# A change to a kernel

A Trainium2 kernel in Tile. Each change is traced through the code before it is run; then its result is given, and at the end why.

## The inputs

From the reference program:

~~~python
D_MODEL = 1024
BATCH = 1
SEQ = 256
DEPTH = 1
MOBA_HEADS = 8
MOBA_HEAD_DIM = 64
MOBA_WIDTH = MOBA_HEADS * MOBA_HEAD_DIM
MOBA_ROT_DIM = MOBA_HEAD_DIM // 4
MOBA_BLOCK = 256
MOBA_TOPK = 3
MOBA_Q_CHUNK = 128
MLA_HEADS = 8
MLA_NOPE = 64
MLA_ROPE = 32
MLA_V = 64
MLA_Q_LORA = 384
MLA_KV_LORA = 256
MLA_WIDTH = MLA_HEADS * MLA_V
MLA_Q_BLOCK = 128
ROPE_THETA = 500000.0
D_FF = 4 * D_MODEL
EPS = 1e-6
IN_WIDTH = 3 * MOBA_WIDTH + MLA_Q_LORA + MLA_KV_LORA + MLA_ROPE + 2 * D_MODEL
DEPTH_2 = 2
N_MIXERS = 2
HG_HEADS = 8
HG_DK = D_MODEL // HG_HEADS
HG_DV = D_MODEL // HG_HEADS
HG_KDIM = HG_HEADS * HG_DK
HG_VDIM = HG_HEADS * HG_DV
HG_CHUNK = 64
N_HGRN = (DEPTH_2 + 1) // 2
LRU_WIDTH = D_MODEL
LRU_BLOCKS = 4
LRU_BW = LRU_WIDTH // LRU_BLOCKS
CONV_WIDTH = 4
LRU_C = 8.0
N_LRU = DEPTH_2 // 2
D_FF_2 = ((8 * D_MODEL // 3 + 255) // 256) * 256
_drawn_inputs = setup_inputs
def setup_inputs(seed=0):
    out = dict(first_inputs(seed))
    for name, value in second_inputs(seed + 1).items():
        if name != "x":
            out[name + "_2"] = value
    return out
def setup_inputs(seed=0):
    import zlib
    import numpy as np
    out = dict(_drawn_inputs(seed))
    spreads = {}
    factors = {'b_gate': 8.0,
     'norm_mix_2': 3.044,
     'norm_ffn_2': 4.676,
     'norm_final_2': 8.176,
     'hgrn_lb_2': 8.0,
     'hgrn_norm_2': 7.107,
     'lru_conv_b_2': 14.922,
     'lru_ba_2': 64.0,
     'lru_bx_2': 64.0}
    for name, (base, spread) in spreads.items():
        noise = np.random.default_rng([zlib.crc32(name.encode()), seed]).standard_normal(out[name].shape)
        drawn = base * np.exp(spread * noise) if base else spread * noise
        out[name] = __import__('jax').numpy.asarray(drawn.astype(out[name].dtype))
    for name, factor in factors.items():
        out[name] = (out[name] * factor).astype(out[name].dtype)
    return out
~~~

## The kernel

This version passes the check below. Parts that the changes do not touch are left out, as marked.

~~~python
import math
from contextlib import ExitStack
import concourse.bass as bass
import concourse.tile as tile
from concourse import mybir
from concourse._compat import with_exitstack
import concourse._compat as _compat
def _warn_once_fixed(msg, *args, **kwargs):
    kwargs.pop("level", None)
    pass
_compat.warn_once_per_call_stack = _warn_once_fixed
_compat.log.warn_once_per_call_stack = _warn_once_fixed
try:
    import concourse.bass as _b
    _b.log.warn_once_per_call_stack = _warn_once_fixed
except Exception:
    pass
F32 = mybir.dt.float32
F32R = mybir.dt.float32r
BF16 = mybir.dt.bfloat16
I32 = mybir.dt.int32
U8 = mybir.dt.uint8
AF = mybir.ActivationFunctionType
ALU = mybir.AluOpType
AX = mybir.AxisListType
P = 128
D = 1024
S = 256
NF = 22
EPS = 1e-6
NEG = -1.0e30
LEVELS = (1, 2, 4, 8, 16, 32, 64)
C_ID, C_CAUSAL, C_LEVEL = 0, 128, 256
C_FREQ = C_LEVEL + 64 * len(LEVELS)
C_SIGN = C_FREQ + 48
C_END = C_SIGN + 48
# ... lines 37 to 39 left out
def tile_two_blocks(ctx: ExitStack, tc: tile.TileContext, io: dict, out: bass.AP):
    nc = tc.nc
    te, act, dve, pool, sp = nc.tensor, nc.scalar, nc.vector, nc.gpsimd, nc.sync
    cst = ctx.enter_context(tc.tile_pool(name="cst", bufs=1))
    wst = ctx.enter_context(tc.tile_pool(name="wst", bufs=3))
    whp = ctx.enter_context(tc.tile_pool(name="whp", bufs=4))
    wlp = ctx.enter_context(tc.tile_pool(name="wlp", bufs=4))
    big = ctx.enter_context(tc.tile_pool(name="big", bufs=23))
    mid = ctx.enter_context(tc.tile_pool(name="mid", bufs=5))
    rows = ctx.enter_context(tc.tile_pool(name="rows", bufs=2))
    sml = ctx.enter_context(tc.tile_pool(name="sml", bufs=8))
    psum = ctx.enter_context(tc.tile_pool(name="psum", bufs=1, space=bass.MemoryType.PSUM))
    serial = [0]
    def _n(p):
        serial[0] += 1
        return f"{p}{serial[0]}"
    def slot(shape, dt=F32):
        return big.tile(shape, dt, name=_n("b"), tag="b")
    def half(shape, dt=F32):
        return mid.tile(shape, dt, name=_n("m"), tag="m")
    def small(shape, dt=F32):
        return sml.tile(shape, dt, name=_n("s"), tag="s")
    def bank(shape, tag, bufs):
        return psum.tile(shape, F32, name=_n("p"), tag=tag, bufs=bufs)
    def pmm(shape):
        return bank(shape, "mm", 4)
    def paux(shape):
        return bank(shape, "aux", 2)
    def ptp(shape):
        return bank(shape, "tp", 2)
    con = cst.tile([P, C_END], F32, name="con")
    vec = cst.tile([P, V_END], F32, name="vec")
    pos_i = cst.tile([P, 2], I32, name="pos_i")
    ident = con[:, C_ID:C_ID + P]
    def row(name, n=D, off=0):
        r = rows.tile([P, n], F32, name=_n("r"), tag="r")
        a = io[name]
        sp.dma_start(r, bass.AP(tensor=a.tensor, offset=a.offset + off, ap=[[0, P], [1, n]]))
        return r
    x = []
    for t in range(2):
        xt = slot([P, D])
        sp.dma_start(xt, io["x"][t])
        x.append(xt)
    sp.dma_start(con, io["con"])
    g_mix = row("g_pre_mix")
    sp.dma_start(pos_i, io["pos"])
    sp.dma_start(vec, io["vec"])
    neg_half = cst.tile([P, 8], F32, name="neg_half")
    dve.memset(neg_half, -0.5)
    half_pi = cst.tile([P, 1], F32, name="half_pi")
    dve.memset(half_pi, math.pi / 2)
    ident_b = cst.tile([P, P], BF16, name="ident_b")
    dve.tensor_copy(ident_b, ident)
    causal_b = cst.tile([P, P], BF16, name="causal_b")
    dve.tensor_copy(causal_b, con[:, C_CAUSAL:C_CAUSAL + P])
    lmask = cst.tile([P, 64 * len(LEVELS)], U8, name="lmask")
    dve.tensor_copy(lmask, con[:, C_LEVEL:C_LEVEL + 64 * len(LEVELS)])
    dmask = cst.tile([P, P], U8, name="dmask")
    dve.tensor_copy(dmask, ident)
    def weights(name, i):
        a = io[name]
        n = a.shape[2]
        st = wst.tile([P, n], F32, name=_n("w"), tag="w")
        sp.dma_start(st, a[i])
        hi = whp.tile([P, n], F32R, name=_n("wh"), tag="wh")
        lo = wlp.tile([P, n], F32R, name=_n("wl"), tag="wl")
        h = n // 2
        for p in range(2):
            s = slice(p * h, (p + 1) * h)
            act.activation(hi[:, s], st[:, s], AF.Copy)
            dve.tensor_tensor(lo[:, s], st[:, s], hi[:, s].bitcast(F32), op=ALU.subtract)
        return hi, lo
    class Split:
        def __init__(self, nk, per=4):
            self.per = per
            self.parts = [(slot([P, min(per, nk - k), S], F32R), slot([P, min(per, nk - k), S], F32R))
                          for k in range(0, nk, per)]
        def h(self, k, c=slice(0, S)):
            return self.parts[k // self.per][0][:, k % self.per, c]
        def l(self, k, c=slice(0, S)):
            return self.parts[k // self.per][1][:, k % self.per, c]
        def write(self, k0, n, src, c=slice(0, S)):
            hi, lo = self.parts[k0 // self.per]
            k = k0 % self.per
            h = hi[:, k:k + n, c]
            act.activation(h, src, AF.Copy)
            dve.tensor_tensor(lo[:, k:k + n, c], src, h.bitcast(F32), op=ALU.subtract)
    def three(o, sh, sl, mh, ml, start, stop):
        te.matmul(o, sh, mh, start=start, stop=False)
        te.matmul(o, sh, ml, start=False, stop=False)
        te.matmul(o, sl, mh, start=False, stop=stop)
    def tok(t):
        return slice(t * P, (t + 1) * P)
    def gemm_tok(X, name, c0, nk, n, kpc):
        ps = [pmm([P, n]) for _ in range(2)]
        for c in range(nk // kpc):
            hi, lo = weights(name, c0 + c)
            hv = hi.rearrange("p (k n) -> p k n", n=n)
            lv = lo.rearrange("p (k n) -> p k n", n=n)
            for t in range(2):
                for kk in range(kpc):
                    k = c * kpc + kk
                    three(ps[t], X.h(k, tok(t)), X.l(k, tok(t)), hv[:, kk], lv[:, kk], k == 0, k == nk - 1)
        return ps
    def gemm_feat(X, name, c, nk=8, ps=None):
        hi, lo = weights(name, c)
        ps = ps if ps is not None else pmm([P, 2, S])
        hv = hi.rearrange("p (m k n) -> p m k n", m=2, k=nk)
        lv = lo.rearrange("p (m k n) -> p m k n", m=2, k=nk)
        for m in range(2):
            for k in range(nk):
                te.matmul(ps[:, m], hv[:, m, k], X.h(k), start=k == 0, stop=False)
                te.matmul(ps[:, m], hv[:, m, k], X.l(k), start=False, stop=False)
                te.matmul(ps[:, m], lv[:, m, k], X.h(k), start=False, stop=k == nk - 1)
        return ps
    class Outer:
        def __init__(self, name, nk):
            self.name, self.nk, self.k = name, nk, 0
            self.ps = None
        def add(self, c, ops):
            if self.ps is None:
                self.ps = [[pmm([P, 512]) for _ in range(2)] for _ in range(2)]
            hi, lo = weights(self.name, c)
            hv = hi.rearrange("p (k n) -> p k n", k=2)
            lv = lo.rearrange("p (k n) -> p k n", k=2)
            for t in range(2):
                for kk in range(2):
                    k = 2 * c + kk
                    xh, xl = ops[kk]
                    f, e = k == 0, k == self.nk - 1
                    o = self.ps[t]
                    ns = [slice(0, 512), slice(512, 1024)]
                    for n in range(2):
                        te.matmul(o[n], xh[:, tok(t)], hv[:, kk, ns[n]], start=f, stop=False)
                    for n in range(2):
                        te.matmul(o[n], xh[:, tok(t)], lv[:, kk, ns[n]], start=False, stop=False)
                    for n in range(2):
                        te.matmul(o[n], xl[:, tok(t)], hv[:, kk, ns[n]], start=False, stop=e)
    def rstd_of(ms, n):
        r = small([P, n])
        pool.tensor_scalar(r, ms, EPS, None, op0=ALU.add)
        pool.tensor_tensor(r, r, neg_half[:, :n], op=ALU.pow)
        return r
    def rstd_row(src, width):
        srcs = src if isinstance(src, list) else [src]
        ms = small([P, len(srcs)])
        for i, s in enumerate(srcs):
            junk = half(list(s.shape)) if s.shape[-1] <= 512 else slot(list(s.shape))
            act.activation(junk, s, AF.Square, scale=1.0 / math.sqrt(width), accum_out=ms[:, i:i + 1])
        if len(srcs) == 1:
            return rstd_of(ms, 1)
        m2 = small([P, 1])
        pool.tensor_tensor(m2, ms[:, 0:1], ms[:, 1:2], op=ALU.add)
        return rstd_of(m2, 1)
    def transpose_in(X, src, nk, t, k0=0):
        for g in range(0, nk, 4):
            n = min(4, nk - g)
            pt = ptp([P, n, P])
            for i in range(n):
                te.transpose(pt[:, i], src[:, (g + i) * P:(g + i + 1) * P], ident)
            X.write(k0 + g, n, pt, tok(t))
    def norm_feat(x, g):
        X = Split(8)
        for t in range(2):
            r = rstd_row(x[t], D)
            xn = slot([P, D])
            dve.scalar_tensor_tensor(xn, x[t], r, g, op0=ALU.mult, op1=ALU.mult)
            transpose_in(X, xn, 8, t)
        return X
    def add_normed(x, ps, g):
        xo = []
        for t in range(2):
            r = rstd_row(ps[t], D)
            o = slot([P, D])
            for n in range(2):
                s = slice(n * 512, (n + 1) * 512)
                dve.scalar_tensor_tensor(o[:, s], ps[t][n], r, g[:, s], op0=ALU.mult, op1=ALU.mult)
                pool.tensor_tensor(o[:, s], o[:, s], x[t][:, s], op=ALU.add)
            xo.append(o)
        return xo
    def add_plain(x, ps):
        xo = []
        for t in range(2):
            o = slot([P, D])
            for n in range(2):
                s = slice(n * 512, (n + 1) * 512)
                dve.tensor_tensor(o[:, s], ps[t][n], x[t][:, s], op=ALU.add)
            xo.append(o)
        return xo
    h = norm_feat(x, g_mix)
    pos_f = cst.tile([P, 2], F32, name="pos_f")
# ... lines 232 to 235 left out
    MAGIC = 1.5 * 2 ** 23
    ang = cst.tile([P, 2, 48], F32, name="ang")
    k1 = cst.tile([P, 2, 48], F32, name="k1")
    k2 = cst.tile([P, 2, 48], F32, name="k2")
# ... lines 240 to 252 left out
    sin_t = cst.tile([P, 2, 48], F32, name="sin_t")
    cos_t = cst.tile([P, 2, 48], F32, name="cos_t")
# ... lines 255 to 258 left out
    lbs = cst.tile([P, 8], F32, name="lbs")
    oml = cst.tile([P, 8], F32, name="oml")
    sp8 = cst.tile([P, 3, 8], F32, name="sp8")
    def small_tables():
# ... lines 263 to 288 left out
        for i, f in enumerate((-8.0, -16.0, 8.0)):
            dve.tensor_scalar(sp8[:, i], q, f, None, op0=ALU.mult)
    def rope(dst, src, nh, r, t):
        o = 0 if r == 16 else 16
        hf = r // 2
        c = cos_t[:, t, o:o + r][:, None].to_broadcast([P, nh, r])
        s0 = sin_t[:, t, o:o + hf][:, None].to_broadcast([P, nh, hf])
        s1 = sin_t[:, t, o + hf:o + r][:, None].to_broadcast([P, nh, hf])
        a, b = half([P, nh, r]), half([P, nh, r])
        pool.tensor_tensor(a, src, c, op=ALU.mult)
        pool.tensor_tensor(b[:, :, :hf], src[:, :, hf:], s0, op=ALU.mult)
        pool.tensor_tensor(b[:, :, hf:], src[:, :, :hf], s1, op=ALU.mult)
        if dst.shape[1] != nh:
            n = dst.shape[1]
            pool.tensor_tensor(dst, a.to_broadcast([P, n, r]), b.to_broadcast([P, n, r]), op=ALU.add)
        else:
            pool.tensor_tensor(dst, a, b, op=ALU.add)
    gq = row("g_q_norm", 384)
    gkv = row("g_kv_norm", 256)
    ps_q = gemm_tok(h, "w_cq", 0, 8, 384, 4)
    ps_kv = gemm_tok(h, "w_ckv", 0, 8, 288, 4)
    kr = []
    cqT, ckvT = Split(3), Split(2)
    kcat = [[slot([P, D])[:, :768].rearrange("p (h d) -> p h d", d=96) for _ in range(2)] for _ in range(1)][0]
    for t in range(2):
        r = rstd_row(ps_q[t], 384)
        cn = half([P, 384])
        dve.scalar_tensor_tensor(cn, ps_q[t], r, gq, op0=ALU.mult, op1=ALU.mult)
# ... lines 317 to 324 left out
    def qkv(i, ropes):
        ps = gemm_tok(h, "w_qkv", 2 * i, 8, 512, 4)
        o = slot([P, 2, 512])
        for t in range(2):
            act.activation(o[:, t], ps[t], AF.Copy)
            if ropes:
                v = o[:, t].rearrange("p (h d) -> p h d", d=64)[:, :, :16]
                rope(v, v, 8, 16, t)
        return o
    def moba_t(o):
        T = slot([P, 4, S])
        for t in range(2):
            pt = ptp([P, 4, P])
            for j in range(4):
                te.transpose(pt[:, j], o[:, t, j * P:(j + 1) * P], ident)
            dve.tensor_copy(T[:, :, tok(t)], pt)
        return T
    q_a = qkv(0, True)
    k_a = qkv(1, True)
    QT = moba_t(q_a)
    KT = moba_t(k_a)
# ... lines 346 to 348 left out
        ps = gemm_tok(cqT, "w_uq", n, 3, 384, 3)
        for t in range(2):
            act.activation(qb[t][:, 4 * n:4 * n + 4], ps[t].rearrange("p (h d) -> p h d", d=96), AF.Copy)
    for t in range(2):
        rope(qb[t][:, :, 64:96], qb[t][:, :, 64:96], 8, 32, t)
    v_b = slot([P, 2, 512])
    ukh, ukl = weights("w_ukv", 0)
    for n in range(2):
        for t in range(2):
            ps = pmm([P, 512])
            for k in range(2):
                c = slice((2 * n + k) * 512, (2 * n + k + 1) * 512)
                three(ps, ckvT.h(k, tok(t)), ckvT.l(k, tok(t)), ukh[:, c], ukl[:, c], k == 0, k == 1)
            kv = ps.rearrange("p (h d) -> p h d", d=128)
            act.activation(kcat[t][:, 4 * n:4 * n + 4, :64], kv[:, :, :64], AF.Copy)
            dve.tensor_copy(v_b[:, t, n * 256:(n + 1) * 256].rearrange("p (h d) -> p h d", d=64), kv[:, :, 64:])
    def mla_t(o):
        T = [slot([P, 4, S]) for _ in range(2)]
        for g in range(2):
            for t in range(2):
                pt = ptp([P, 4, P])
                for j in range(4):
                    te.transpose(pt[:96, j], o[t][:, 4 * g + j], ident)
                dve.tensor_copy(T[g][:96, :, tok(t)], pt[:96])
        return T
    QBT = mla_t(qb)
    KBT = mla_t(kcat)
    def attention(qk, v, scale):
        O = Split(4)
# ... lines 378 to 414 left out
    def qk_moba(hd):
        e = hd % 2
        return QT[e * 64:(e + 1) * 64, hd // 2], KT[e * 64:(e + 1) * 64, hd // 2]
    def qk_mla(hd):
        return QBT[hd // 4][:96, hd % 4], KBT[hd // 4][:96, hd % 4]
    OA = attention(qk_moba, v_a, 64 ** -0.5)
    small_tables()
    OB = attention(qk_mla, v_b, 96 ** -0.5)
    gates = [slot([P, 2, 2, S]) for _ in range(4)]
    for j in range(8):
        ps = gemm_feat(h, "w_gate", j)
        for ab in range(2):
# ... lines 427 to 430 left out
    g_post = row("g_post_mix")
    g_mlp = row("g_pre_mlp")
    M = Split(8)
    mix_out = Outer("w_out", 8)
    for c in range(4):
        hi, lo = weights("w_branch", c)
        hv = hi.rearrange("p (m a k n) -> p m a k n", m=2, a=2, k=4)
        lv = lo.rearrange("p (m a k n) -> p m a k n", m=2, a=2, k=4)
        mg = half([P, 2, S])
        for m in range(2):
            ps = paux([P, 2, S])
            for ab, O in enumerate((OA, OB)):
                for k in range(4):
                    te.matmul(ps[:, ab], hv[:, m, ab, k], O.h(k), start=k == 0, stop=False)
                    te.matmul(ps[:, ab], hv[:, m, ab, k], O.l(k), start=False, stop=False)
                    te.matmul(ps[:, ab], lv[:, m, ab, k], O.h(k), start=False, stop=k == 3)
            pr = half([P, 2, S])
            dve.tensor_tensor(pr, ps, gates[c][:, m], op=ALU.mult)
            dve.tensor_tensor(mg[:, m], pr[:, 0], pr[:, 1], op=ALU.add)
        M.write(2 * c, 2, mg)
    for c in range(4):
        mix_out.add(c, [(M.h(2 * c + i), M.l(2 * c + i)) for i in range(2)])
    x = add_normed(x, mix_out.ps, g_post)
    h = norm_feat(x, g_mlp)
    g_pmlp = row("g_post_mlp")
    down = Outer("w_down", 32)
    pend = []
    for j in range(16):
        ps = gemm_feat(h, "w_up", j, ps=paux([P, 2, S]))
        r = half([P, 2, S])
        act.activation(r, ps, AF.Relu)
        m = Split(2)
        pool.tensor_tensor(r, r, r, op=ALU.mult)
        m.write(0, 2, r)
        pend.append((j, m))
        if len(pend) > 1:
            i, m = pend.pop(0)
            down.add(i, [(m.h(0), m.l(0)), (m.h(1), m.l(1))])
    for i, m in pend:
        down.add(i, [(m.h(0), m.l(0)), (m.h(1), m.l(1))])
    x = add_normed(x, down.ps, g_pmlp)
    def swiglu(x, l):
        h = norm_feat(x, row("norm_ffn", off=l * D))
        o = Outer("w_fout%d" % l, NF)
        pend = []
        parts = []
        for j in range(NF):
            ps = gemm_feat(h, "w_fin%d" % l, j, ps=paux([P, 2, S]))
            g = half([P, S])
            act.activation(g, ps[:, 0], AF.Silu)
            if j % 2 == 0:
                m = Split(2)
            dve.tensor_tensor(g, ps[:, 1], g, op=ALU.mult)
            m.write(j % 2, 1, g[:, None])
            parts.append((m.h(j % 2), m.l(j % 2)))
            if j >= 2 and j % 2 == 0:
                o.add(j // 2 - 1, parts[j - 2:j])
        o.add(NF // 2 - 1, parts[NF - 2:])
        return add_plain(x, o.ps)
    h = norm_feat(x, row("norm_mix"))
    fT, qT, kT = ([slot([P, 4, S]) for _ in range(2)] for _ in range(3))
    for c in range(4):
        ps = gemm_feat(h, "w_hgf", c)
        sg, sn = half([P, 2, S]), half([P, 2, S])
        act.activation(sg, ps, AF.Sigmoid)
        act.activation(sn, ps, AF.Sigmoid, scale=-1.0)
# ... lines 497 to 501 left out
    for c in range(4):
        ps = gemm_feat(h, "w_hgq", c)
        act.activation(qT[c // 2][:, 2 * (c % 2):2 * (c % 2) + 2], ps, AF.Silu)
    v = [slot([P, D]) for _ in range(2)]
    for n in range(2):
        ps = gemm_tok(h, "w_hgv", 2 * n, 8, 512, 4)
        for t in range(2):
            act.activation(v[t][:, n * 512:(n + 1) * 512], ps[t], AF.Copy)
    gT = [slot([P, 4, S]) for _ in range(2)]
    G = Split(8)
    Ad, Ax = [], []
    for g in range(2):
        q, k, f = qT[g], kT[g], fT[g]
        A = slot([P, 4, 2, P])
# ... lines 516 to 527 left out
    T = list(fT)
# ... lines 529 to 551 left out
    O = [[None, None], [None, None]]
    for g in range(2):
        ps = paux([P, 4, P])
        for i in range(4):
            te.matmul(ps[:, i], kT[g][:, i, tok(0)], qT[g][:, i, tok(1)], start=True, stop=True)
        A = half([P, 4, P])
# ... lines 558 to 576 left out
        ps = gemm_feat(h, "w_hgg", c)
        act.activation(gT[c // 2][:, 2 * (c % 2):2 * (c % 2) + 2], ps, AF.Silu)
    mix_out = Outer("w_hgo", 8)
    for t in range(2):
        for g in range(2):
# ... lines 582 to 585 left out
            dve.scalar_tensor_tensor(og, pt, vec[:, V_HNORM:V_HNORM + 1], gT[g][:, :, tok(t)],
                                     op0=ALU.mult, op1=ALU.mult)
            G.write(4 * g, 4, og, tok(t))
    for c in range(4):
        mix_out.add(c, [(G.h(2 * c + i), G.l(2 * c + i)) for i in range(2)])
    x = add_plain(x, mix_out.ps)
    x = swiglu(x, 0)
    h = norm_feat(x, row("norm_mix", off=D))
    UC = Split(8)
    uc = [slot([P, 4, S]) for _ in range(2)]
    for c in range(4):
        ps = gemm_feat(h, "w_lu", c)
        for m in range(2):
# ... lines 599 to 602 left out
            for d in (1, 2, 3):
                dve.scalar_tensor_tensor(u[:, d:], ps[:, m, :S - d], cw(3 - d), u[:, d:],
                                         op0=ALU.mult, op1=ALU.add)
        UC.write(2 * c, 2, uc[c // 2][:, 2 * (c % 2):2 * (c % 2) + 2])
    rr, ig = ([slot([P, 4, S]) for _ in range(2)] for _ in range(2))
    for c in range(2):
        hi, lo = weights("w_ax", c)
        hv = hi.rearrange("p (b a m k n) -> p b a m k n", b=2, a=2, m=2, k=2)
        lv = lo.rearrange("p (b a m k n) -> p b a m k n", b=2, a=2, m=2, k=2)
        for b in range(2):
            for a, (dst, vb) in enumerate(((rr, V_BA), (ig, V_BX))):
                ps = pmm([P, 2, S])
                for m in range(2):
                    for k in range(2):
                        kk = 4 * c + 2 * b + k
                        te.matmul(ps[:, m], hv[:, b, a, m, k], UC.h(kk), start=k == 0, stop=False)
                        te.matmul(ps[:, m], hv[:, b, a, m, k], UC.l(kk), start=False, stop=False)
                        te.matmul(ps[:, m], lv[:, b, a, m, k], UC.h(kk), start=False, stop=k == 1)
# ... lines 621 to 638 left out
    mix_out = Outer("w_lo", 8)
    G = Split(8)
    for c in range(4):
        ps = gemm_feat(h, "w_ly", c)
# ... lines 643 to 646 left out
    for c in range(4):
        mix_out.add(c, [(G.h(2 * c + i), G.l(2 * c + i)) for i in range(2)])
    x = add_plain(x, mix_out.ps)
    x = swiglu(x, 1)
    g = row("norm_final")
    for t in range(2):
        r = rstd_row(x[t], D)
        o = slot([P, D])
        dve.scalar_tensor_tensor(o, x[t], r, g, op0=ALU.mult, op1=ALU.mult)
        sp.dma_start(out[0, tok(t)], o)
def _constants(np):
    c = np.zeros((P, C_END), np.float32)
    i = np.arange(P)
    c[:, C_ID:C_ID + P] = np.eye(P)
    c[:, C_CAUSAL:C_CAUSAL + P] = np.where(i[None, :] > i[:, None], NEG, 0.0)
    for n, s in enumerate(LEVELS):
        j = np.arange(64)
        m = ((i[:, None] // (2 * s)) == (j[None, :] // s)) & ((i[:, None] // s) % 2 == 0)
        c[:, C_LEVEL + 64 * n:C_LEVEL + 64 * (n + 1)] = m
    o = C_FREQ
    for r in (16, 32):
        f = np.float32(500000.0) ** (-np.arange(r // 2, dtype=np.float32) * np.float32(2.0 / r))
        c[:, o:o + r] = np.concatenate([f, f])
        c[:, C_SIGN + o - C_FREQ:C_SIGN + o - C_FREQ + r] = np.repeat([-1.0, 1.0], r // 2)
        o += r
    return c
def _layout(np, i):
    def tok(w, kpc, n):
        K, N = w.shape
        a = w.reshape(K // (128 * kpc), kpc, 128, N // n, n).transpose(3, 0, 2, 1, 4)
        return a.reshape(-1, 128, kpc * n)
    def feat(w):
        K, M = w.shape
        return w.reshape(K // 128, 128, M // 256, 2, 128).transpose(2, 1, 3, 0, 4).reshape(M // 256, 128, -1)
    def pair(w):
        K, M = w.shape
        return w.reshape(K // 128, 128, 2, M // 256, 128).transpose(3, 1, 2, 0, 4).reshape(M // 256, 128, -1)
    def col(v):
        return v.reshape(-1, 128).T
# ... lines 686 to 694 left out
    a["w_cq"] = tok(w[:, 1536:1920], 4, 384)
    a["w_ckv"] = tok(w[:, 1920:2208], 4, 288)
    a["w_qkv"] = tok(w[:, :1536], 4, 512)
    a["w_gate"] = pair(w[:, 2208:])
    a["w_uq"] = tok(i["w_uq"][0], 3, 384)
    a["w_ukv"] = i["w_ukv"][0].reshape(2, 128, 2, 512).transpose(1, 2, 0, 3).reshape(1, 128, 2048)
    br = np.stack([i["w_branch_a"][0], i["w_branch_b"][0]]).reshape(2, 4, 128, 4, 2, 128)
    a["w_branch"] = br.transpose(3, 2, 4, 0, 1, 5).reshape(4, 128, 2048)
    a["w_out"] = tok(i["w_out"][0], 2, D)
    a["w_up"] = feat(i["w_up"][0])
    a["w_down"] = tok(i["w_down"][0], 2, D)
    hw = i["hgrn_w_in_2"][0]
    a["w_hgq"] = feat(hw[:, :1024])
    a["w_hgf"] = feat(hw[:, 1024:2048])
    a["w_hgv"] = tok(hw[:, 2048:3072], 4, 512)
    a["w_hgg"] = feat(hw[:, 3072:])
    a["w_hgo"] = tok(i["hgrn_w_out_2"][0], 2, D)
    lw = i["lru_w_in_2"][0]
    a["w_ly"] = feat(lw[:, :1024])
    a["w_lu"] = feat(lw[:, 1024:])
    ax = np.stack([i["lru_wa_2"][0], i["lru_wx_2"][0]]).reshape(2, 2, 2, 2, 128, 2, 128)
    a["w_ax"] = ax.transpose(1, 4, 2, 0, 5, 3, 6).reshape(2, 128, 2048)
    a["w_lo"] = tok(i["lru_w_out_2"][0], 2, D)
    for l in range(2):
        a["w_fin%d" % l] = pair(i["ffn_w_in_2"][l])
        a["w_fout%d" % l] = tok(i["ffn_w_out_2"][l], 2, D)
# ... lines 721 to 725 left out
def kernel(**inputs):
# ... lines 727 to 732 left out
    arrays, io = {}, {}
    for name, a in _layout(_np, {k: _np.asarray(v) for k, v in inputs.items()}).items():
        a = _np.ascontiguousarray(a)
        arrays[f"in_{name}_dram"] = a
        io[name] = nc.dram_tensor(f"in_{name}_dram", a.shape, _mybir.dt.from_np(a.dtype), kind="ExternalInput").ap()
    out = nc.dram_tensor("out_0_dram", (1, S, D), _mybir.dt.float32, kind="ExternalOutput").ap()
# ... lines 739 to 743 left out
~~~

## The check

Each version is built for the chip and then run in the instruction-level simulator with its race detector on. The run must end, and the outputs must be finite and agree with the reference within bounds. A version can fail by a data race, a semaphore race, a deadlock, NaN or inf, wrong values, a read of memory that it has not written, or a refusal by the build. The simulator fills memory that was never written with NaN and refuses most reads of bytes that still belong to an earlier tile. Tile gives a tile its slot at its first write; tiles of one tag take their slots in the order in which the code first writes them, while other ready work may be reordered; a deadlock over slots is found when the kernel is built.

## Change 1, to the kernel above

~~~diff
--- before.py
+++ after.py
@@ -29,6 +29,9 @@
 NF = 22
 EPS = 1e-6
 NEG = -1.0e30
+N_ST, N_W, N_BIG, N_MID = 4, 8, 22, 7
+HOLD = 3
+AHEAD = 3
 LEVELS = (1, 2, 4, 8, 16, 32, 64)
 C_ID, C_CAUSAL, C_LEVEL = 0, 128, 256
 C_FREQ = C_LEVEL + 64 * len(LEVELS)
@@ -41,11 +44,11 @@
     nc = tc.nc
     te, act, dve, pool, sp = nc.tensor, nc.scalar, nc.vector, nc.gpsimd, nc.sync
     cst = ctx.enter_context(tc.tile_pool(name="cst", bufs=1))
-    wst = ctx.enter_context(tc.tile_pool(name="wst", bufs=3))
-    whp = ctx.enter_context(tc.tile_pool(name="whp", bufs=4))
-    wlp = ctx.enter_context(tc.tile_pool(name="wlp", bufs=4))
-    big = ctx.enter_context(tc.tile_pool(name="big", bufs=23))
-    mid = ctx.enter_context(tc.tile_pool(name="mid", bufs=5))
+    wst = ctx.enter_context(tc.tile_pool(name="wst", bufs=N_ST))
+    whp = ctx.enter_context(tc.tile_pool(name="whp", bufs=N_W))
+    wlp = ctx.enter_context(tc.tile_pool(name="wlp", bufs=N_W))
+    big = ctx.enter_context(tc.tile_pool(name="big", bufs=N_BIG))
+    mid = ctx.enter_context(tc.tile_pool(name="mid", bufs=N_MID))
     rows = ctx.enter_context(tc.tile_pool(name="rows", bufs=2))
     sml = ctx.enter_context(tc.tile_pool(name="sml", bufs=8))
     psum = ctx.enter_context(tc.tile_pool(name="psum", bufs=1, space=bass.MemoryType.PSUM))
@@ -76,11 +79,14 @@
         a = io[name]
         sp.dma_start(r, bass.AP(tensor=a.tensor, offset=a.offset + off, ap=[[0, P], [1, n]]))
         return r
-    x = []
-    for t in range(2):
-        xt = slot([P, D])
-        sp.dma_start(xt, io["x"][t])
-        x.append(xt)
+    def load_x():
+        x = []
+        for t in range(2):
+            xt = slot([P, D])
+            sp.dma_start(xt, io["x"][t])
+            x.append(xt)
+        return x
+    x = load_x()
     sp.dma_start(con, io["con"])
     g_mix = row("g_pre_mix")
     sp.dma_start(pos_i, io["pos"])
@@ -104,17 +110,18 @@
         sp.dma_start(st, a[i])
         hi = whp.tile([P, n], F32R, name=_n("wh"), tag="wh")
         lo = wlp.tile([P, n], F32R, name=_n("wl"), tag="wl")
-        h = n // 2
-        for p in range(2):
-            s = slice(p * h, (p + 1) * h)
-            act.activation(hi[:, s], st[:, s], AF.Copy)
-            dve.tensor_tensor(lo[:, s], st[:, s], hi[:, s].bitcast(F32), op=ALU.subtract)
+        act.activation(hi, st, AF.Copy)
+        dve.tensor_tensor(lo, st, hi.bitcast(F32), op=ALU.subtract)
         return hi, lo
     class Split:
         def __init__(self, nk, per=4):
             self.per = per
-            self.parts = [(slot([P, min(per, nk - k), S], F32R), slot([P, min(per, nk - k), S], F32R))
-                          for k in range(0, nk, per)]
+            if nk <= 2:
+                both = slot([P, 2, nk, S], F32R)
+                self.parts = [(both[:, 0], both[:, 1])]
+            else:
+                self.parts = [(slot([P, min(per, nk - k), S], F32R), slot([P, min(per, nk - k), S], F32R))
+                              for k in range(0, nk, per)]
         def h(self, k, c=slice(0, S)):
             return self.parts[k // self.per][0][:, k % self.per, c]
         def l(self, k, c=slice(0, S)):
@@ -131,51 +138,63 @@
         te.matmul(o, sl, mh, start=False, stop=stop)
     def tok(t):
         return slice(t * P, (t + 1) * P)
-    def gemm_tok(X, name, c0, nk, n, kpc):
+    def gemm_tok(X, name, c0, nk, n, kpc, order=(0, 1)):
         ps = [pmm([P, n]) for _ in range(2)]
-        for c in range(nk // kpc):
-            hi, lo = weights(name, c0 + c)
-            hv = hi.rearrange("p (k n) -> p k n", n=n)
-            lv = lo.rearrange("p (k n) -> p k n", n=n)
-            for t in range(2):
-                for kk in range(kpc):
-                    k = c * kpc + kk
-                    three(ps[t], X.h(k, tok(t)), X.l(k, tok(t)), hv[:, kk], lv[:, kk], k == 0, k == nk - 1)
+        w = [weights(name, c0 + c) for c in range(nk // kpc)]
+        for t in order:
+            for k in range(nk):
+                hi, lo = w[k // kpc]
+                c = slice((k % kpc) * n, (k % kpc + 1) * n)
+                three(ps[t], X.h(k, tok(t)), X.l(k, tok(t)), hi[:, c], lo[:, c], k == 0, k == nk - 1)
         return ps
     def gemm_feat(X, name, c, nk=8, ps=None):
-        hi, lo = weights(name, c)
         ps = ps if ps is not None else pmm([P, 2, S])
-        hv = hi.rearrange("p (m k n) -> p m k n", m=2, k=nk)
-        lv = lo.rearrange("p (m k n) -> p m k n", m=2, k=nk)
         for m in range(2):
+            hi, lo = weights(name, 2 * c + m)
+            hv = hi.rearrange("p (k n) -> p k n", k=nk)
+            lv = lo.rearrange("p (k n) -> p k n", k=nk)
             for k in range(nk):
-                te.matmul(ps[:, m], hv[:, m, k], X.h(k), start=k == 0, stop=False)
-                te.matmul(ps[:, m], hv[:, m, k], X.l(k), start=False, stop=False)
-                te.matmul(ps[:, m], lv[:, m, k], X.h(k), start=False, stop=k == nk - 1)
+                te.matmul(ps[:, m], hv[:, k], X.h(k), start=k == 0, stop=False)
+                te.matmul(ps[:, m], hv[:, k], X.l(k), start=False, stop=False)
+                te.matmul(ps[:, m], lv[:, k], X.h(k), start=False, stop=k == nk - 1)
         return ps
+    def gemm_ahead(X, name, n, use):
+        w = [[weights(name, 2 * c + i) for i in range(2)] for c in range(n)]
+        for t in range(2):
+            for c in range(n):
+                ps = paux([P, 256])
+                for k in range(8):
+                    hi, lo = w[c][k // 4]
+                    s = slice((k % 4) * 256, (k % 4 + 1) * 256)
+                    three(ps, X.h(k, tok(t)), X.l(k, tok(t)), hi[:, s], lo[:, s], k == 0, k == 7)
+                use(c, t, ps)
     class Outer:
         def __init__(self, name, nk):
-            self.name, self.nk, self.k = name, nk, 0
+            self.name, self.nk = name, nk
             self.ps = None
-        def add(self, c, ops):
+            self.late = []
+        def part(self, t, k, w, xh, xl):
+            hi, lo = w
+            f, e = k == 0, k == self.nk - 1
+            ns = [slice(0, 512), slice(512, 1024)]
+            for n in range(2):
+                te.matmul(self.ps[t][n], xh[:, tok(t)], hi[:, ns[n]], start=f, stop=False)
+            for n in range(2):
+                te.matmul(self.ps[t][n], xh[:, tok(t)], lo[:, ns[n]], start=False, stop=False)
+            for n in range(2):
+                te.matmul(self.ps[t][n], xl[:, tok(t)], hi[:, ns[n]], start=False, stop=e)
+        def add(self, k, xh, xl):
             if self.ps is None:
                 self.ps = [[pmm([P, 512]) for _ in range(2)] for _ in range(2)]
-            hi, lo = weights(self.name, c)
-            hv = hi.rearrange("p (k n) -> p k n", k=2)
-            lv = lo.rearrange("p (k n) -> p k n", k=2)
-            for t in range(2):
-                for kk in range(2):
-                    k = 2 * c + kk
-                    xh, xl = ops[kk]
-                    f, e = k == 0, k == self.nk - 1
-                    o = self.ps[t]
-                    ns = [slice(0, 512), slice(512, 1024)]
-                    for n in range(2):
-                        te.matmul(o[n], xh[:, tok(t)], hv[:, kk, ns[n]], start=f, stop=False)
-                    for n in range(2):
-                        te.matmul(o[n], xh[:, tok(t)], lv[:, kk, ns[n]], start=False, stop=False)
-                    for n in range(2):
-                        te.matmul(o[n], xl[:, tok(t)], hv[:, kk, ns[n]], start=False, stop=e)
+            w = weights(self.name, k)
+            self.part(0, k, w, xh, xl)
+            if k < self.nk - 2 * HOLD:
+                self.part(1, k, w, xh, xl)
+            else:
+                self.late.append((k, w, xh, xl))
+        def finish(self):
+            for k, w, xh, xl in self.late:
+                self.part(1, k, w, xh, xl)
     def rstd_of(ms, n):
         r = small([P, n])
         pool.tensor_scalar(r, ms, EPS, None, op0=ALU.add)
@@ -199,35 +218,37 @@
             for i in range(n):
                 te.transpose(pt[:, i], src[:, (g + i) * P:(g + i + 1) * P], ident)
             X.write(k0 + g, n, pt, tok(t))
-    def norm_feat(x, g):
-        X = Split(8)
+    def norm_tile(X, xt, g, t):
+        r = rstd_row(xt, D)
+        xn = slot([P, D])
+        for n in range(2):
+            s = slice(n * 512, (n + 1) * 512)
+            dve.scalar_tensor_tensor(xn[:, s], xt[:, s], r, g[:, s], op0=ALU.mult, op1=ALU.mult)
+        transpose_in(X, xn, 8, t)
+    def residual(x, o, g_post, g_next, last=None):
+        X = Split(8) if g_next is not None else None
+        new = []
         for t in range(2):
-            r = rstd_row(x[t], D)
-            xn = slot([P, D])
-            dve.scalar_tensor_tensor(xn, x[t], r, g, op0=ALU.mult, op1=ALU.mult)
-            transpose_in(X, xn, 8, t)
-        return X
-    def add_normed(x, ps, g):
-        xo = []
-        for t in range(2):
-            r = rstd_row(ps[t], D)
-            o = slot([P, D])
+            if t:
+                o.finish()
+            xt = slot([P, D])
+            r = rstd_row(o.ps[t], D) if g_post is not None else None
             for n in range(2):
                 s = slice(n * 512, (n + 1) * 512)
-                dve.scalar_tensor_tensor(o[:, s], ps[t][n], r, g[:, s], op0=ALU.mult, op1=ALU.mult)
-                pool.tensor_tensor(o[:, s], o[:, s], x[t][:, s], op=ALU.add)
-            xo.append(o)
-        return xo
-    def add_plain(x, ps):
-        xo = []
-        for t in range(2):
-            o = slot([P, D])
-            for n in range(2):
-                s = slice(n * 512, (n + 1) * 512)
-                dve.tensor_tensor(o[:, s], ps[t][n], x[t][:, s], op=ALU.add)
-            xo.append(o)
-        return xo
-    h = norm_feat(x, g_mix)
+                if r is not None:
+                    dve.scalar_tensor_tensor(xt[:, s], o.ps[t][n], r, g_post[:, s], op0=ALU.mult, op1=ALU.mult)
+                    dve.tensor_tensor(xt[:, s], xt[:, s], x[t][:, s], op=ALU.add)
+                else:
+                    dve.tensor_tensor(xt[:, s], o.ps[t][n], x[t][:, s], op=ALU.add)
+            new.append(xt)
+            if X is not None:
+                norm_tile(X, xt, g_next, t)
+            else:
+                last(t, xt)
+        return new, X
+    h = Split(8)
+    for t in range(2):
+        norm_tile(h, x[t], g_mix, t)
     pos_f = cst.tile([P, 2], F32, name="pos_f")
     dve.tensor_copy(pos_f, pos_i)
     C1 = 6.28125
@@ -305,10 +326,10 @@
             pool.tensor_tensor(dst, a, b, op=ALU.add)
     gq = row("g_q_norm", 384)
     gkv = row("g_kv_norm", 256)
-    ps_q = gemm_tok(h, "w_cq", 0, 8, 384, 4)
-    ps_kv = gemm_tok(h, "w_ckv", 0, 8, 288, 4)
+    ps_q = gemm_tok(h, "w_cq", 0, 8, 384, 2)
+    ps_kv = gemm_tok(h, "w_ckv", 0, 8, 288, 2)
     kr = []
-    cqT, ckvT = Split(3), Split(2)
+    cqT, ckvT = Split(3), Split(2, per=2)
     kcat = [[slot([P, D])[:, :768].rearrange("p (h d) -> p h d", d=96) for _ in range(2)] for _ in range(1)][0]
     for t in range(2):
         r = rstd_row(ps_q[t], 384)
@@ -323,7 +344,7 @@
         act.activation(k_[:, 0], ps_kv[t][:, 256:288], AF.Copy)
         rope(kcat[t][:, :, 64:96], k_, 1, 32, t)
     def qkv(i, ropes):
-        ps = gemm_tok(h, "w_qkv", 2 * i, 8, 512, 4)
+        ps = gemm_tok(h, "w_qkv", 4 * i, 8, 512, 2)
         o = slot([P, 2, 512])
         for t in range(2):
             act.activation(o[:, t], ps[t], AF.Copy)
@@ -352,12 +373,12 @@
     for t in range(2):
         rope(qb[t][:, :, 64:96], qb[t][:, :, 64:96], 8, 32, t)
     v_b = slot([P, 2, 512])
-    ukh, ukl = weights("w_ukv", 0)
     for n in range(2):
+        ukh, ukl = weights("w_ukv", n)
         for t in range(2):
             ps = pmm([P, 512])
             for k in range(2):
-                c = slice((2 * n + k) * 512, (2 * n + k + 1) * 512)
+                c = slice(k * 512, (k + 1) * 512)
                 three(ps, ckvT.h(k, tok(t)), ckvT.l(k, tok(t)), ukh[:, c], ukl[:, c], k == 0, k == 1)
             kv = ps.rearrange("p (h d) -> p h d", d=128)
             act.activation(kcat[t][:, 4 * n:4 * n + 4, :64], kv[:, :, :64], AF.Copy)
@@ -430,64 +451,96 @@
         act.activation(gates[j], gates[j], AF.Sigmoid)
     g_post = row("g_post_mix")
     g_mlp = row("g_pre_mlp")
+    x = load_x()
     M = Split(8)
     mix_out = Outer("w_out", 8)
     for c in range(4):
-        hi, lo = weights("w_branch", c)
-        hv = hi.rearrange("p (m a k n) -> p m a k n", m=2, a=2, k=4)
-        lv = lo.rearrange("p (m a k n) -> p m a k n", m=2, a=2, k=4)
         mg = half([P, 2, S])
         for m in range(2):
+            hi, lo = weights("w_branch", 2 * c + m)
+            hv = hi.rearrange("p (a k n) -> p a k n", a=2, k=4)
+            lv = lo.rearrange("p (a k n) -> p a k n", a=2, k=4)
             ps = paux([P, 2, S])
             for ab, O in enumerate((OA, OB)):
                 for k in range(4):
-                    te.matmul(ps[:, ab], hv[:, m, ab, k], O.h(k), start=k == 0, stop=False)
-                    te.matmul(ps[:, ab], hv[:, m, ab, k], O.l(k), start=False, stop=False)
-                    te.matmul(ps[:, ab], lv[:, m, ab, k], O.h(k), start=False, stop=k == 3)
+                    te.matmul(ps[:, ab], hv[:, ab, k], O.h(k), start=k == 0, stop=False)
+                    te.matmul(ps[:, ab], hv[:, ab, k], O.l(k), start=False, stop=False)
+                    te.matmul(ps[:, ab], lv[:, ab, k], O.h(k), start=False, stop=k == 3)
             pr = half([P, 2, S])
             dve.tensor_tensor(pr, ps, gates[c][:, m], op=ALU.mult)
             dve.tensor_tensor(mg[:, m], pr[:, 0], pr[:, 1], op=ALU.add)
         M.write(2 * c, 2, mg)
-    for c in range(4):
-        mix_out.add(c, [(M.h(2 * c + i), M.l(2 * c + i)) for i in range(2)])
-    x = add_normed(x, mix_out.ps, g_post)
-    h = norm_feat(x, g_mlp)
+    for k in range(8):
+        mix_out.add(k, M.h(k), M.l(k))
+    x, h = residual(x, mix_out, g_post, g_mlp)
+    def square_relu(dst, ps):
+        r = half(list(ps.shape))
+        act.activation(r, ps, AF.Relu)
+        dve.tensor_tensor(dst, r, r, op=ALU.mult)
     g_pmlp = row("g_post_mlp")
     down = Outer("w_down", 32)
+    ms = {}
+    def up_ahead(c, t, ps):
+        if t == 0:
+            ms[c] = Split(2, per=2)
+        m = half([P, 256])
+        square_relu(m, ps)
+        transpose_in(ms[c], m, 2, t)
+    gemm_ahead(h, "w_upa", AHEAD, up_ahead)
     pend = []
-    for j in range(16):
-        ps = gemm_feat(h, "w_up", j, ps=paux([P, 2, S]))
-        r = half([P, 2, S])
-        act.activation(r, ps, AF.Relu)
-        m = Split(2)
-        pool.tensor_tensor(r, r, r, op=ALU.mult)
-        m.write(0, 2, r)
-        pend.append((j, m))
-        if len(pend) > 1:
-            i, m = pend.pop(0)
-            down.add(i, [(m.h(0), m.l(0)), (m.h(1), m.l(1))])
-    for i, m in pend:
-        down.add(i, [(m.h(0), m.l(0)), (m.h(1), m.l(1))])
-    x = add_normed(x, down.ps, g_pmlp)
-    def swiglu(x, l):
-        h = norm_feat(x, row("norm_ffn", off=l * D))
+    for j in range(AHEAD, 16):
+        ps = gemm_feat(h, "w_up", j - AHEAD, ps=paux([P, 2, S]))
+        m = half([P, 2, S])
+        square_relu(m, ps)
+        ms[j] = Split(2, per=2)
+        ms[j].write(0, 2, m)
+        for i in sorted(i for i in ms if i < j):
+            m = ms.pop(i)
+            for q in range(2):
+                down.add(2 * i + q, m.h(q), m.l(q))
+    for i, m in ms.items():
+        for q in range(2):
+            down.add(2 * i + q, m.h(q), m.l(q))
+    x, h = residual(x, down, g_pmlp, row("norm_mix"))
+    def swiglu(x, h, l, g_next, last=None):
         o = Outer("w_fout%d" % l, NF)
-        pend = []
-        parts = []
-        for j in range(NF):
-            ps = gemm_feat(h, "w_fin%d" % l, j, ps=paux([P, 2, S]))
+        ms = {}
+        def ahead(c, t, ps):
+            if t == 0 and c % 2 == 0:
+                ms[c // 2] = Split(2, per=2)
+            g = half([P, P])
+            act.activation(g, ps[:, :P], AF.Silu)
+            dve.tensor_tensor(g, ps[:, P:], g, op=ALU.mult)
+            pt = ptp([P, 1, P])
+            te.transpose(pt[:, 0], g, ident)
+            ms[c // 2].write(c % 2, 1, pt, tok(t))
+        gemm_ahead(h, "w_fina%d" % l, AHEAD, ahead)
+        for j in range(AHEAD, NF):
+            ps = gemm_feat(h, "w_fin%d" % l, j - AHEAD, ps=paux([P, 2, S]))
             g = half([P, S])
             act.activation(g, ps[:, 0], AF.Silu)
+            dve.tensor_tensor(g, ps[:, 1], g, op=ALU.mult)
             if j % 2 == 0:
-                m = Split(2)
-            dve.tensor_tensor(g, ps[:, 1], g, op=ALU.mult)
-            m.write(j % 2, 1, g[:, None])
-            parts.append((m.h(j % 2), m.l(j % 2)))
-            if j >= 2 and j % 2 == 0:
-                o.add(j // 2 - 1, parts[j - 2:j])
-        o.add(NF // 2 - 1, parts[NF - 2:])
-        return add_plain(x, o.ps)
-    h = norm_feat(x, row("norm_mix"))
+                ms[j // 2] = Split(2, per=2)
+            ms[j // 2].write(j % 2, 1, g[:, None])
+            for i in sorted(i for i in ms if 2 * i + 1 < j):
+                m = ms.pop(i)
+                for q in range(2):
+                    o.add(2 * i + q, m.h(q), m.l(q))
+        for i, m in ms.items():
+            for q in range(2):
+                o.add(2 * i + q, m.h(q), m.l(q))
+        return residual(x, o, None, g_next, last)
+    v = [slot([P, D]) for _ in range(2)]
+    w = [weights("w_hgv", i) for i in range(8)]
+    for t in range(2):
+        for n in range(2):
+            ps = pmm([P, 512])
+            for k in range(8):
+                hi, lo = w[4 * n + k // 2]
+                c = slice((k % 2) * 512, (k % 2 + 1) * 512)
+                three(ps, h.h(k, tok(t)), h.l(k, tok(t)), hi[:, c], lo[:, c], k == 0, k == 7)
+            act.activation(v[t][:, n * 512:(n + 1) * 512], ps, AF.Copy)
     fT, qT, kT = ([slot([P, 4, S]) for _ in range(2)] for _ in range(3))
     for c in range(4):
         ps = gemm_feat(h, "w_hgf", c)
@@ -502,11 +555,6 @@
     for c in range(4):
         ps = gemm_feat(h, "w_hgq", c)
         act.activation(qT[c // 2][:, 2 * (c % 2):2 * (c % 2) + 2], ps, AF.Silu)
-    v = [slot([P, D]) for _ in range(2)]
-    for n in range(2):
-        ps = gemm_tok(h, "w_hgv", 2 * n, 8, 512, 4)
-        for t in range(2):
-            act.activation(v[t][:, n * 512:(n + 1) * 512], ps[t], AF.Copy)
     gT = [slot([P, 4, S]) for _ in range(2)]
     G = Split(8)
     Ad, Ax = [], []
@@ -586,15 +634,14 @@
             dve.scalar_tensor_tensor(og, pt, vec[:, V_HNORM:V_HNORM + 1], gT[g][:, :, tok(t)],
                                      op0=ALU.mult, op1=ALU.mult)
             G.write(4 * g, 4, og, tok(t))
-    for c in range(4):
-        mix_out.add(c, [(G.h(2 * c + i), G.l(2 * c + i)) for i in range(2)])
-    x = add_plain(x, mix_out.ps)
-    x = swiglu(x, 0)
-    h = norm_feat(x, row("norm_mix", off=D))
+    for k in range(8):
+        mix_out.add(k, G.h(k), G.l(k))
+    x, h = residual(x, mix_out, None, row("norm_ffn"))
+    x, h = swiglu(x, h, 0, row("norm_mix", off=D))
     UC = Split(8)
     uc = [slot([P, 4, S]) for _ in range(2)]
-    for c in range(4):
-        ps = gemm_feat(h, "w_lu", c)
+    us = {}
+    def conv(c, ps):
         for m in range(2):
             j = 2 * c + m
             u = uc[j // 4][:, j % 4]
@@ -604,20 +651,32 @@
                 dve.scalar_tensor_tensor(u[:, d:], ps[:, m, :S - d], cw(3 - d), u[:, d:],
                                          op0=ALU.mult, op1=ALU.add)
         UC.write(2 * c, 2, uc[c // 2][:, 2 * (c % 2):2 * (c % 2) + 2])
+    def u_ahead(c, t, ps):
+        if t == 0:
+            us[c] = pmm([P, 2, S])
+        u = half([P, 256])
+        act.activation(u, ps, AF.Copy)
+        for m in range(2):
+            te.transpose(us[c][:, m, tok(t)], u[:, m * P:(m + 1) * P], ident)
+        if t:
+            conv(c, us[c])
+    gemm_ahead(h, "w_lua", AHEAD, u_ahead)
+    for c in range(AHEAD, 4):
+        conv(c, gemm_feat(h, "w_lu", c - AHEAD))
     rr, ig = ([slot([P, 4, S]) for _ in range(2)] for _ in range(2))
     for c in range(2):
-        hi, lo = weights("w_ax", c)
-        hv = hi.rearrange("p (b a m k n) -> p b a m k n", b=2, a=2, m=2, k=2)
-        lv = lo.rearrange("p (b a m k n) -> p b a m k n", b=2, a=2, m=2, k=2)
         for b in range(2):
+            hi, lo = weights("w_ax", 2 * c + b)
+            hv = hi.rearrange("p (a m k n) -> p a m k n", a=2, m=2, k=2)
+            lv = lo.rearrange("p (a m k n) -> p a m k n", a=2, m=2, k=2)
             for a, (dst, vb) in enumerate(((rr, V_BA), (ig, V_BX))):
                 ps = pmm([P, 2, S])
                 for m in range(2):
                     for k in range(2):
                         kk = 4 * c + 2 * b + k
-                        te.matmul(ps[:, m], hv[:, b, a, m, k], UC.h(kk), start=k == 0, stop=False)
-                        te.matmul(ps[:, m], hv[:, b, a, m, k], UC.l(kk), start=False, stop=False)
-                        te.matmul(ps[:, m], lv[:, b, a, m, k], UC.h(kk), start=False, stop=k == 1)
+                        te.matmul(ps[:, m], hv[:, a, m, k], UC.h(kk), start=k == 0, stop=False)
+                        te.matmul(ps[:, m], hv[:, a, m, k], UC.l(kk), start=False, stop=False)
+                        te.matmul(ps[:, m], lv[:, a, m, k], UC.h(kk), start=False, stop=k == 1)
                 for m in range(2):
                     j = 4 * c + 2 * b + m
                     act.activation(dst[c][:, 2 * b + m], ps[:, m], AF.Sigmoid, bias=vec[:, vb + j:vb + j + 1])
@@ -644,16 +703,18 @@
         act.activation(y, ps, AF.Gelu_apprx_tanh)
         dve.tensor_tensor(y, y, uc[c // 2][:, 2 * (c % 2):2 * (c % 2) + 2], op=ALU.mult)
         G.write(2 * c, 2, y)
-    for c in range(4):
-        mix_out.add(c, [(G.h(2 * c + i), G.l(2 * c + i)) for i in range(2)])
-    x = add_plain(x, mix_out.ps)
-    x = swiglu(x, 1)
-    g = row("norm_final")
-    for t in range(2):
-        r = rstd_row(x[t], D)
-        o = slot([P, D])
-        dve.scalar_tensor_tensor(o, x[t], r, g, op0=ALU.mult, op1=ALU.mult)
-        sp.dma_start(out[0, tok(t)], o)
+    for k in range(8):
+        mix_out.add(k, G.h(k), G.l(k))
+    x, h = residual(x, mix_out, None, row("norm_ffn", off=D))
+    g_fin = row("norm_final")
+    def final(t, xt):
+        r = rstd_row(xt, D)
+        for n in range(2):
+            s = slice(n * 512, (n + 1) * 512)
+            o = half([P, 512])
+            dve.scalar_tensor_tensor(o, xt[:, s], r, g_fin[:, s], op0=ALU.mult, op1=ALU.mult)
+            sp.dma_start(out[0, tok(t), s], o)
+    swiglu(x, h, 1, None, final)
 def _constants(np):
     c = np.zeros((P, C_END), np.float32)
     i = np.arange(P)
@@ -677,10 +738,10 @@
         return a.reshape(-1, 128, kpc * n)
     def feat(w):
         K, M = w.shape
-        return w.reshape(K // 128, 128, M // 256, 2, 128).transpose(2, 1, 3, 0, 4).reshape(M // 256, 128, -1)
+        return w.reshape(K // 128, 128, M // 128, 128).transpose(2, 1, 0, 3).reshape(M // 128, 128, -1)
     def pair(w):
         K, M = w.shape
-        return w.reshape(K // 128, 128, 2, M // 256, 128).transpose(3, 1, 2, 0, 4).reshape(M // 256, 128, -1)
+        return w.reshape(K, 2, M // 256, 128).transpose(0, 2, 1, 3).reshape(K, M)
     def col(v):
         return v.reshape(-1, 128).T
     w = i["w_in"][0]
@@ -692,32 +753,36 @@
     a["norm_mix"] = i["norm_mix_2"].reshape(-1)
     a["norm_ffn"] = i["norm_ffn_2"].reshape(-1)
     a["norm_final"] = i["norm_final_2"]
-    a["w_cq"] = tok(w[:, 1536:1920], 4, 384)
-    a["w_ckv"] = tok(w[:, 1920:2208], 4, 288)
-    a["w_qkv"] = tok(w[:, :1536], 4, 512)
-    a["w_gate"] = pair(w[:, 2208:])
+    a["w_cq"] = tok(w[:, 1536:1920], 2, 384)
+    a["w_ckv"] = tok(w[:, 1920:2208], 2, 288)
+    a["w_qkv"] = tok(w[:, :1536], 2, 512)
+    a["w_gate"] = feat(pair(w[:, 2208:]))
     a["w_uq"] = tok(i["w_uq"][0], 3, 384)
-    a["w_ukv"] = i["w_ukv"][0].reshape(2, 128, 2, 512).transpose(1, 2, 0, 3).reshape(1, 128, 2048)
+    a["w_ukv"] = tok(i["w_ukv"][0], 2, 512)
     br = np.stack([i["w_branch_a"][0], i["w_branch_b"][0]]).reshape(2, 4, 128, 4, 2, 128)
-    a["w_branch"] = br.transpose(3, 2, 4, 0, 1, 5).reshape(4, 128, 2048)
-    a["w_out"] = tok(i["w_out"][0], 2, D)
-    a["w_up"] = feat(i["w_up"][0])
-    a["w_down"] = tok(i["w_down"][0], 2, D)
+    a["w_branch"] = br.transpose(3, 4, 2, 0, 1, 5).reshape(8, 128, 1024)
+    a["w_out"] = tok(i["w_out"][0], 1, D)
+    a["w_up"] = feat(i["w_up"][0][:, AHEAD * 256:])
+    a["w_upa"] = tok(i["w_up"][0][:, :AHEAD * 256], 4, 256)
+    a["w_down"] = tok(i["w_down"][0], 1, D)
     hw = i["hgrn_w_in_2"][0]
     a["w_hgq"] = feat(hw[:, :1024])
     a["w_hgf"] = feat(hw[:, 1024:2048])
-    a["w_hgv"] = tok(hw[:, 2048:3072], 4, 512)
+    a["w_hgv"] = tok(hw[:, 2048:3072], 2, 512)
     a["w_hgg"] = feat(hw[:, 3072:])
-    a["w_hgo"] = tok(i["hgrn_w_out_2"][0], 2, D)
+    a["w_hgo"] = tok(i["hgrn_w_out_2"][0], 1, D)
     lw = i["lru_w_in_2"][0]
     a["w_ly"] = feat(lw[:, :1024])
-    a["w_lu"] = feat(lw[:, 1024:])
-    ax = np.stack([i["lru_wa_2"][0], i["lru_wx_2"][0]]).reshape(2, 2, 2, 2, 128, 2, 128)
-    a["w_ax"] = ax.transpose(1, 4, 2, 0, 5, 3, 6).reshape(2, 128, 2048)
-    a["w_lo"] = tok(i["lru_w_out_2"][0], 2, D)
+    a["w_lu"] = feat(lw[:, 1024 + AHEAD * 256:])
+    a["w_lua"] = tok(lw[:, 1024:1024 + AHEAD * 256], 4, 256)
+    ax = np.stack([i["lru_wa_2"][0], i["lru_wx_2"][0]]).reshape(2, 4, 2, 128, 2, 128)
+    a["w_ax"] = ax.transpose(1, 3, 0, 4, 2, 5).reshape(4, 128, 1024)
+    a["w_lo"] = tok(i["lru_w_out_2"][0], 1, D)
     for l in range(2):
-        a["w_fin%d" % l] = pair(i["ffn_w_in_2"][l])
-        a["w_fout%d" % l] = tok(i["ffn_w_out_2"][l], 2, D)
+        f = pair(i["ffn_w_in_2"][l])
+        a["w_fina%d" % l] = tok(f[:, :AHEAD * 256], 4, 256)
+        a["w_fin%d" % l] = feat(f[:, AHEAD * 256:])
+        a["w_fout%d" % l] = tok(i["ffn_w_out_2"][l], 1, D)
     a["vec"] = np.concatenate([col(v) for v in (
         i["b_gate"], i["hgrn_lb_2"][0], i["hgrn_lb_2"][1], i["lru_conv_w_2"], i["lru_conv_b_2"],
         i["lru_ba_2"], i["lru_bx_2"], i["lru_lambda_2"], i["hgrn_norm_2"])], axis=1)
~~~

### Trace

1. The hunks in diff order.
 - Constants `N_ST, N_W, N_BIG, N_MID = 4, 8, 22, 7`, `HOLD`, `AHEAD`; the pools take these depths.
 - `load_x` is called twice (tag "b").
 - `weights` uses one activation and one subtract per tile.
 - `Split` with nk <= 2 packs hi and lo in one slot.
 - `gemm_tok`, `gemm_feat`: smaller weight tiles. New `gemm_ahead`. `Outer` defers token tile 1 for its last 6 steps.
 - `norm_tile`, `residual` replace the norm and add helpers.
 - Callers: MLA, branch, MLP, `swiglu`, `w_hgv` moved ahead of `w_hgf`, LRU (`us` in tag "mm"), `final`.
 - Layouts: `feat`, `pair`, `tok` factors, `w_branch`, `w_ax`, ahead arrays.

2. Space. The widest weight tile is `w_uq`, 3*384 = 1152 floats, 4608 bytes; the others are at most 1024 floats. Weight pools: (4+8+8)*4608 = 92160, against (3+4+4)*8192 = 90112. big: 22*4096 = 90112 against 94208. mid: 7*2048 = 14336 against 10240. rows: 8192. The four sum to 204800 against 202752, so growth is 2048 bytes.
 Visible cst is con 3200, vec about 97 floats (416 padded), masks and ident 1088, five 384-byte tables 1920, and small ones about 288: about 6912. sml at 32 bytes a slot is 256. Total is about 211968; the Trainium skill's SBUF page leaves about 208 KiB, 212992. The printed tiles fit by about 1 KiB. Left-out tiles could use that; the printed lines show no overflow.

3. Do the new weight layouts index alike? `feat` gives (M/128, 128, 8*128), block 2c+m, k-major; `gemm_feat` reads `2 * c + m` with "(k n)". `pair` puts column halves a=0,1 side by side in 256-column groups, so block 2c+m is half m, as `ps[:, 0]` and `ps[:, 1]` need. For `w_fina`, `tok(f[:, :768], 4, 256)` gives index 2c+i, and `w[c][k // 4]` with slice (k%4)*256 matches; columns :P are the Silu half. Later columns start at 768 and are read with `j - AHEAD`: 13 groups for up, 19 for fin (22*256 = 5632 columns), 1 for lu. All agree.

4. Other layouts. `w_branch` transposed to (c, m, p, a, k, n) matches `2 * c + m` and "(a k n)". `w_ax` becomes (block, p, a, m, k, n), read with `2 * c + b`. `w_ukv` as `tok(…, 2, 512)` is (n, p, k, 512), with c = k*512. `w_hgv` is n-major with 4 K-chunks: `w[4 * n + k // 2]`. `w_qkv` has 4 chunks per part: `4 * i`. Each closes by index.

5. Can `weights` stall on 8 slots? `w_hgv` holds exactly 8 pairs, with staging cycling over 4. Before it, `down` holds late pairs k = 26..31. First-write order near the end is 26, 27, up (2 for j=15), 28, 29, 30, 31: eight, of which the up pair is freed by its own matmuls. `finish` stands in `residual` at t=1, ahead of `w_hgv`, and needs only those pairs, ms tiles and PSUM banks already held. The six are then freed and the eight can come. In `swiglu`, late k = 16..21: at j=21 four are held plus two fin, then 20 and 21 arrive; maximum 8 with the fin pair included. `gemm_ahead` holds 6 and follows a `finish`. No cycle.

6. PSUM banks: mm 4, aux 2, tp 2, eight in all. `Outer` holds all four mm; while it is open, callers use `paux` and `ptp`. `u_ahead` takes three mm banks (us[0..2]) after the preceding `swiglu` Outer. us[0] and us[1] can follow tile 0's reads; us[2] may wait for tile 1's reads, which stand earlier in code and depend only on `finish`. c=3 takes the fourth, or one freed by `conv`. Closed.

7. Does a transpose into half a bank spoil the other? us[c] receives four transposes, none accumulating. The PSUM page of the Trainium skill says a flagged write clears bits and leaves data, so earlier quarters survive; `conv` runs at t=1 after all four. In `Outer`, each `ps[t][n]` is its own bank with one start at k=0; delaying part 1 keeps its k order: k=0,1 immediate and 2..7 late for nk=8. Stop is on k = nk-1. Sums complete.

8. Are all parts of ms written before `add`? MLP: `up_ahead` creates ms[0..2] at t=0 and writes tok(0), tok(1). At j=3, i=0,1,2 are popped, k = 0..5. At j=15, i=14; the tail gives k=30,31. `swiglu`: ms[0] from c=0,1; ms[1] from c=2, its second half at j=3. At j=3, 2i+1<3 pops only 0; at j=4 it pops 1. At j=20 it pops 9; the tail gives i=10, k=20,21. Every k once, in order; `sorted` makes a list before the pop.

9. Packed Split: `both` is [P, 2, nk, S] = 4096 bytes at nk=2, one slot. Views hi and lo are disjoint halves, k // per is 0. A single tile lives until the last late matmul reads it. Fine.

10. Slots of "b" fall from 23 to 22: can an early writer starve? First block: the original x is released after its norm and reloaded after the gates, saving two throughout attention, and ckvT saves one. At the reload: h 4, OA 2, OB 2, gates 4, x 2 = 14; M brings 18. `residual` with late parts: x 2, source Split 4, new 2, X 4, junk and xn, about 14 to 16. MLP late ms add only 3.
 HGRN: x 2, h 4, v 2, f/q/k 6 = 14, plus Ad 2 in partly left-out lines. Its set matches the earlier order's, as v was already alive there; whether it needs the 23rd slot cannot be read. LRU: x 2, h 4, UC 4, uc 2, rr 2, ig 2 = 16, with UC freed after `w_ax` before G 4. Printed lines show no starvation; the HGRN peak stays unproved.

11. Rows, 2 slots: g_post and g_mlp serve the first `residual`; g_pmlp and norm_mix are loaded after in code and reuse their slots. norm_ffn then norm_mix off=D follow the same way, and `g_fin` joins the last norm_ffn row. No third is needed at once.

12. Operands. `dve.tensor_tensor(dst, r, r)` is SBUF only. `g` from `ps[:, P:]` has one PSUM input. Pool work moved to dve touches no PSUM. In `residual`, xt is first written by dve from the bank, then added with x. `final` writes half tiles, each column range covered once by DMA. The names `w`, `ms`, `us`, `load_x` are defined before use.

13. Weighing: layouts, accumulation order, weight slots and banks close. What remains is capacity: about 1 KiB of SBUF and the 22-slot HGRN phase, whose lines are partly left out. The riskiest new access is the late read of held weights and ms tiles; it closes on `o.finish()` standing before any later eight-slot user. Forecast: a pass, with deadlock over "b" the main alternative, then a space refusal.

Verdict before the run: it passes the check (chance of passing: 80 in 100).

### Result

The version passed the check.

## Why change 1 passed

A near version deadlocked:

~~~text
DeadlockException: Deadlock detected!
Tile r986_5476 (needed by I-5477, InstDMACopy from kernel.py::80) is waiting for a slot of tag 'r' of pool 'rows' (bufs=2); all of that tag's slots are held by r437_2279, r729_3968.
Tile m475_2450 (needed by I-2453, InstTensorTensor from kernel.py::476) is waiting for a slot of tag 'm' of pool 'mid' (bufs=7); all of that tag's slots are held by m457_2342, m458_2343, m463_2378, m464_2379, m469_2414, m470_2415, m476_2451.
Tile p486_2527 (needed by I-2534, InstMatmult from kernel.py::154) is waiting for a slot of tag 'aux' of pool 'psum' (bufs=2); all of that tag's slots are held by p478_2459, p482_2493.
[cut]
~~~

From that version to this one:

~~~diff
--- before.py
+++ after.py
@@ -117,7 +117,10 @@
         def __init__(self, nk, per=4):
             self.per = per
-            new = slot if min(per, nk) > 2 else half
-            self.parts = [(new([P, min(per, nk - k), S], F32R), new([P, min(per, nk - k), S], F32R))
-                          for k in range(0, nk, per)]
+            if nk <= 2:
+                both = slot([P, 2, nk, S], F32R)
+                self.parts = [(both[:, 0], both[:, 1])]
+            else:
+                self.parts = [(slot([P, min(per, nk - k), S], F32R), slot([P, min(per, nk - k), S], F32R))
+                              for k in range(0, nk, per)]
         def h(self, k, c=slice(0, S)):
             return self.parts[k // self.per][0][:, k % self.per, c]
~~~

The place most likely to break is `gemm_ahead(h, "w_upa", AHEAD, up_ahead)`. Its token loop is outermost, so the three `Split(2, per=2)` made at t=0 stay unfinished until t=1 and are read only by the later `down.add`.

In the near version `new = slot if min(per, nk) > 2 else half` takes two "m" tiles for each. The message fits: m457/m458, m463/m464 and m469/m470 are the three Splits, six of the seven slots. m476 is the `r` of `square_relu` for c=0, t=1, and m475 is its destination `m`. m475 has no slot. m476 is freed only by the multiply that writes m475, and the Splits await t=1. By serial number p478 and p482 are the t=1 banks of c=1 and c=2, and p486 is that of j=3, so that wait and the "r" wait are likely downstream.

The rule, from the message and the stated slot behaviour, is that a tile keeps its slot until its last reader is done. Here `both = slot([P, 2, nk, S], F32R)` moves each Split to one "b" slot. Tag "m" then carries only `m` and `r` for each step, against `N_MID` = 7. The old kernel drew its Splits from "b" too.

On a chip. No chip run of this version is shown, and a pass in the simulator leaves that open.

The trace in hindsight. Step 9 decided it, with "4096 bytes at nk=2, one slot", but stopped at size, view and lifetime. No step counted the live "m" tiles; step 13 put the deadlock risk on "b", while the near version's lay on "m". Two per step in `up_ahead`, against seven, closes that. Step 2's byte total, 211968 against about 208 KiB, recounts correctly but rests on an unprinted `V_END`, and step 10's HGRN peak rests on left-out lines. The pass settles that both fit under the checker.

To carry over. When a change holds several results across an outer loop before their readers run, count the live tiles of every tag they draw on, temporaries of the next step included, against that tag's `bufs`.
